# A change to a kernel

A Trainium2 kernel in raw Bass. Each change is traced through the code before it is run; then its result is given, and at the end why.

## The inputs

From the reference program:

~~~python
D_MODEL = 1024
BATCH = 1
SEQ = 1024
DEPTH = 2
CHUNK = 64
N_MEM = 256
EPS = 1e-6
A_HEADS = 8
A_HEAD_DIM = 64
A_WIDTH = A_HEADS * A_HEAD_DIM
IDX_HEADS = 4
IDX_DIM = 64
TOPK_MAX = 256
Q_BLOCK = 128
S5_WIDTH = D_MODEL - A_WIDTH
S5_GROUP = 16
S5_GROUPS = S5_WIDTH // S5_GROUP
S5_STATE = 64
CONV_WIDTH = 3
X_HEADS = 4
X_HEAD_DIM = 128
X_WIDTH = X_HEADS * X_HEAD_DIM
D_FF = 2816
N_EVEN = (DEPTH + 1) // 2
N_ODD = DEPTH // 2
EVEN_SPLIT_SIZES = (A_WIDTH, A_HEAD_DIM, A_HEAD_DIM, IDX_HEADS * IDX_DIM, IDX_DIM, IDX_HEADS, S5_WIDTH)
EVEN_IN = A_WIDTH + 2 * A_HEAD_DIM + IDX_HEADS * IDX_DIM + IDX_DIM + IDX_HEADS + S5_WIDTH
kernel_name = "hybrid_dsa_s5_shortconv_trunk"
~~~

The reference program's inputs, by name, type and shape:

~~~text
x: float32 [1, 1024, 1024]
mem: float32 [1, 256, 1024]
norm_mix: float32 [2, 1024]
norm_x: float32 [2, 1024]
norm_mem: float32 [2, 1024]
norm_ffn: float32 [2, 1024]
even_w_in: float32 [1, 1024, 1476]
even_w_out: float32 [1, 1024, 1024]
a_q_norm: float32 [1, 64]
a_k_norm: float32 [1, 64]
s5_lam_re: float32 [1, 32, 64]
s5_lam_im: float32 [1, 32, 64]
s5_log_step: float32 [1, 32]
s5_b_re: float32 [1, 32, 64, 16]
s5_b_im: float32 [1, 32, 64, 16]
s5_c_re: float32 [1, 32, 16, 64]
s5_c_im: float32 [1, 32, 16, 64]
s5_d: float32 [1, 512]
s5_w_glu: float32 [1, 512, 512]
s5_b_glu: float32 [1, 512]
odd_w_in: float32 [1, 1024, 3072]
odd_conv_w: float32 [1, 3, 1024]
odd_conv_b: float32 [1, 1024]
odd_w_out: float32 [1, 1024, 1024]
x_w_q: float32 [2, 1024, 512]
x_w_kv: float32 [2, 1024, 1024]
x_w_o: float32 [2, 512, 1024]
x_q_norm: float32 [2, 128]
x_k_norm: float32 [2, 128]
f_w_up: float32 [2, 1024, 5632]
f_conv_w: float32 [2, 3, 2816]
f_conv_b: float32 [2, 2816]
f_w_down: float32 [2, 2816, 1024]
~~~

## The kernel

This version passes the check below. Parts that the changes do not touch are left out, as marked.

~~~python
from contextlib import ExitStack
import concourse.bass as bass
from concourse import mybir
F32 = mybir.dt.float32
R32 = mybir.dt.float32r
ACT = mybir.ActivationFunctionType
ALU = mybir.AluOpType
AXX = mybir.AxisListType.X
P = 128
D = 1024
T = 1024
KT = D // P
HALF = 512
NBLK = T // P
CHUNK = 64
TOPK = 256
AH, AD = 8, 64
IH = 4
S5L = 8
NCH = T // S5L
NG, GC, NS = 32, 16, 64
NPR = NG // 2
# ... lines 23 to 26 left out
GRP = 2
# ... lines 28 to 30 left out
NEG = -1.0e30
VW = AD + IH
# ... lines 33 to 36 left out
RAW, WSL = 2, 4
# ... lines 38 to 43 left out
PANEL0, TILE0 = {}, {}
_p = _t = 0
for _n, _a, _b in PHASES:
    PANEL0[_n], TILE0[_n] = _p, _t
    _p += _a
    _t += _b
NPANEL, NTILE = _p, _t
# ... lines 51 to 61 left out
NPAR = _c
# ... lines 63 to 65 left out
    before = NORMS[:NORMS.index(tag)]
# ... lines 67 to 77 left out
def build(nc, A):
    ctx = ExitStack()
    with ctx:
        sems = {}
        def S(name):
            if name not in sems:
                sems[name] = ctx.enter_context(nc.semaphore(name))
            return sems[name]
        base = [16512]
        def region(nbytes):
            at = base[0]
            base[0] += (nbytes + 31) // 32 * 32
            return at
        def at(name, shape, dt, offset):
            return nc.alloc_sbuf_tensor_at(name, shape, dt, offset=offset)
        K = 1024
        oX, oGX, oRAW, oWS, oHID = region(32 * K), region(64 * K), region(RAW * 4 * K), region(WSL * 8 * K), region(32 * K)
        oKV, oR, oSQ = region(8 * K), region(4 * K), region(4 * K)
        oT0 = region(4 * (T + 8))
# ... lines 97 to 103 stand in the diff
        GL = at("GL", [P, KT, T], R32, oGX + 32 * K)
        RAWS = at("RAWS", [P, RAW, 8, P], F32, oRAW)
        WH = at("WH", [P, WSL, 8, P], R32, oWS)
# ... lines 107 to 109 left out
        R = at("R", [P, T], F32, oR)
        SQ = at("SQ", [P, T], F32, oSQ)
        T0 = at("T0", [P, T + 8], F32, oT[0])
        TT = [None] + [at(f"T{i}", [P, T], F32, oT[i]) for i in range(1, 5)]
        PAR = at("PAR", [P, NSMALL], F32, oPAR)
        ident = at("ident", [P, P], F32, oCON)
# ... lines 116 to 118 left out
        rT = at("rT", [P, NBLK], F32, oSM)
        rTa = at("rTa", [P, NBLK], F32, oSM + 32)
        fq = at("fq", [P, 64], F32, oSM + 64)
# ... lines 122 to 127 stand in the diff
        IK = at("IK", [P, T], F32, oHID + 28 * K)
        WVR = at("WVR", [P, 8, VW], F32, oKV)
# ... lines 130 to 168 stand in the diff
        ME = at("ME", [P, KT, M], F32, oHID)
        MH = at("MH", [P, KT, M], R32, oHID + 8 * K)
        ML = at("ML", [P, KT, M], R32, oHID + 16 * K)
# ... lines 172 to 179 left out
        PS = nc.alloc_psum_tensor("PS", [P, 8, HALF], F32)
# ... lines 181 to 183 left out
        def bank2(b):
            return PS[:, b:b + 2, :].rearrange("p a b -> p (a b)")
        def par(name, i=0, w=1):
            c = PCOLS[name]
            return PAR[:, c + i:c + i + w]
        UD = nc.dram_tensor("u_bounce", [NG, GC, S5L, NCH], F32, kind="Internal").ap()
        YD = nc.dram_tensor("y_bounce", [NG, GC, S5L, NCH], F32, kind="Internal").ap()
        mm = nc.tensor.matmul
        block = ctx.enter_context(nc.Block())
        @block.sync
        def _(sp):
# ... lines 195 to 208 left out
        def _(pool):
# ... lines 210 to 224 left out
            g.tensor_copy(WVH[:], WVR[:]).then_inc(S("wv_hi"), 1)
            pool.wait_ge(S("wv_hi"), 1)
            g.tensor_tensor(WVL[:], WVR[:], WVH[:].bitcast(F32), ALU.subtract).then_inc(S("wv"), 1)
            def split(n, s):
                r = s % RAW
                g.tensor_copy(WH[:, s, :, :], RAWS[:, r, :, :]).then_inc(S("ws_hi"), 1)
                pool.wait_ge(S("ws_hi"), n + 1)
                g.tensor_tensor(WL[:, s, :, :], RAWS[:, r, :, :], WH[:, s, :, :].bitcast(F32),
# ... lines 233 to 252 stand in the diff
                pe.wait_ge(S("ws_full"), it + (n + 1))
            def open_acc(t, it=0):
                if not (isinstance(it, int) and t + it < 2):
                    pe.wait_ge(S("acc_free"), it + (t - 1))
# ... lines 257 to 271 left out
                pe.sem_inc(S("ws_free"), 1)
# ... lines 273 to 277 left out
            def norm_b(tag):
                pe.wait_ge(S("diag"), norm_base("diag", tag) + 1)
                for h in range(2):
# ... lines 281 to 286 stand in the diff
            for m in range(12):
                open_panel(n0 + m)
                gemm(n0 + m, t0 + m, GH, GL,
                     ready=(lambda k: pe.wait_ge(S("gx"), k + 1)) if m == 0 else None)
                pe.wait_ge(S("acc_full"), t0 + m + 1)
                done_panel()
                if m == 0:
# ... lines 294 to 320 stand in the diff
                    b = 4 + q
# ... lines 322 to 328 stand in the diff
                    ins.then_inc(S("wt_full"), 1)
            pe.wait_ge(S("cp_ready"), 1)
            for rnd in range(2):
                for q in range(4):
                    e, half = q // 2, q % 2
                    pe.wait_ge(S("wt_evac"), 5 + q) if rnd == 0 else pe.wait_ge(S("ks_evac"), q + 1)
                    for j in range(4):
                        pr = rnd * 8 + half * 4 + j
                        rows = slice(e * 64, e * 64 + 64)
# ... lines 338 to 356 left out
            for rnd in range(2):
                for q in range(4):
# ... lines 359 to 361 left out
                    for j in range(4):
                        pr = rnd * 8 + half * 4 + j
                        gidx = 2 * pr + e
                        rows = slice(e * 64, e * 64 + 64)
# ... lines 366 to 373 left out
            for m in range(4):
                if m % 2 == 0:
                    open_panel(n0 + m // 2)
                gemm(n0 + m // 2, t0 + m, GH, GL, kt=4, k0=4 * (m % 2))
                if m % 2:
# ... lines 379 to 441 stand in the diff
            for m in range(8):
                open_panel(n0 + m)
                gemm(n0 + m, t0 + m, GH, GL)
                pe.wait_ge(S("acc_full"), t0 + m + 1)
# ... lines 446 to 595 left out
        def _(act):
            a = nc.scalar
            def gx(tag, k, n=None):
# ... lines 599 to 604 left out
                else:
                    if k >= 3:
                        act.wait_ge(S("sqa"), norm_base("sqa", tag) + k - 2)
                    a.activation(TT[2 + k % 2][:], X[:, k, :], ACT.Square).then_inc(S("sqt"), 1)
            def norm(tag, both=True):
                act.wait_ge(S("na"), norm_base("na", tag) + 1)
                act.wait_ge(S("con"), 8)
                a.activation(rTa[:], PS[:, 4, 0:NBLK], ACT.Sqrt, bias=epsc[:, 0:1], scale=1.0 / D).then_inc(S("rta"), 1)
                if both:
                    act.wait_ge(S("nb"), norm_base("nb", tag) + 1)
                    a.activation(R[:], bank2(5), ACT.Copy).then_inc(S("R"), 1)
# ... lines 616 to 621 stand in the diff
                    act.wait_ge(S("q_ms"), j - 1)
                else:
                    act.wait_ge(S("sqa"), KT - 1)
                a.activation(TT[2 + j % 2][:], Q[:, j, :], ACT.Square).then_inc(S("q_sq"), 1)
            act.wait_ge(S("k_copy"), 1)
            act.wait_ge(S("q_ms"), 4)
            a.activation(TT[2][:], KK[:], ACT.Square).then_inc(S("k_sq"), 1)
            act.wait_ge(S("k_ms"), 1)
# ... lines 630 to 643 stand in the diff
            a.activation(SV[:, 3, :], SV[:, 1, :], ACT.Exp).then_inc(S("mag"), 1)
            a.activation(SV[:, 4, :], SV[:, 1, :], ACT.Exp, scale=float(S5L)).then_inc(S("mag"), 1)
# ... lines 646 to 652 stand in the diff
                    a.activation(dst[:, 4 * q:4 * q + 4, :].rearrange("p a b -> p (a b)"), PS[:, 4 + q, :],
                                 ACT.Copy).then_inc(S("wt_evac"), 1)
# ... lines 655 to 673 left out
            for s in range(S5L):
                act.dma_start(YD[:, :, s, :].rearrange("g c j -> c g j"), YS[s * GC:(s + 1) * GC, :, :]).then_inc(S("y_out"), 16)
            act.wait_ge(S("y_out"), 8 * 16)
            act.dma_start(YT[:], YD.rearrange("(a g) c s j -> (g c) a s j", a=4)).then_inc(S("yt_in"), 16)
            act.wait_ge(S("yt_in"), 16)
            for m in range(4):
                a.activation(YB[:, m, :].rearrange("p (j s) -> p s j", s=S5L), YT[:, m, :, :],
                             ACT.Gelu_apprx_tanh).then_inc(S("yb_gelu"), 1)
                act.wait_ge(S("yb_gelu"), m + 1)
# ... lines 683 to 715 stand in the diff
                act.wait_ge(S("me_ss"), 1 * l + 1)
                a.activation(MR[:, 1, :], PS[:, 7, 0:M], ACT.Sqrt, bias=epsc[:, 0:1], scale=1.0 / D).then_inc(S("me_rms"), 1)
                for k in range(KT):
                    act.wait_ge(S("me_n"), 8 * l + k + 1)
                    a.activation(MH[:, k, :], ME[:, k, :], ACT.Copy).then_inc(S("mh"), 1)
                act.wait_ge(S("xk_raw"), 1 * l + 1)
                a.activation(TT[4][:], XKt[:].rearrange("p a b -> p (a b)"), ACT.Square).then_inc(S("xk_sq"), 1)
# ... lines 723 to 733 left out
                for b in range(NBLK):
# ... lines 735 to 737 left out
                    for h in range(XH):
                        ins = a.activation(XP[b % 2][:, h, :], PS[:, 4 + h // 2, (h % 2) * M:(h % 2 + 1) * M], ACT.Exp,
                                           bias=sm1[:, h:h + 1], scale=fq[:, b * 4 + h:b * 4 + h + 1],
                                           accum_out=sm2[:, h:h + 1])
# ... lines 742 to 751 left out
            def grouped(tag, l, ngrp, nxt):
                hid = S("hh")
                norm(GROUPED_NORM[tag])
                def tile(f, cnt, j, it=0):
                    c = it + cnt
                    if tag == "odd":
                        w2, bias = par("ocw", 16 + f), par("ocb", f)
                    else:
                        c0, c1 = PCOLS[f"fcw{l}"] + 2 * FT, PCOLS[f"fcb{l}"]
                        if isinstance(f, int):
                            w2, bias = PAR[:, c0 + f:c0 + f + 1], PAR[:, c1 + f:c1 + f + 1]
                        else:
                            w2, bias = PAR[:, bass.ds(f + c0, 1)], PAR[:, bass.ds(f + c1, 1)]
# ... lines 765 to 796 left out
            grouped("mlp1", 1, NGRP, None)
            for k in range(KT):
# ... lines 799 to 806 stand in the diff
            chain = [0]
            def link(ins):
                chain[0] += 1
                ins.then_inc(S("dve_chain"), 1)
                dve.wait_ge(S("dve_chain"), chain[0])
# ... lines 812 to 840 left out
            dve.wait_ge(S("R"), 1)
            def evac(t, it=0):
# ... lines 843 to 889 stand in the diff
            sv = lambda i: SV[:, i, :]
            mul = lambda o, x, y: link(v.tensor_tensor(o, x, y, ALU.mult))
            add = lambda o, x, y: link(v.tensor_tensor(o, x, y, ALU.add))
# ... lines 893 to 965 left out
                w *= 2
# ... lines 967 to 974 stand in the diff
            ktmp = TM[0:GC, 0:4, :].rearrange("p a (b c) -> p (a b) c", c=GC)
            link(v.tensor_tensor(ktmp, ident[0:GC, 0:GC].rearrange("p (o c) -> p o c", o=1).broadcast_to(dsh),
                                 S5P[0:GC, od:od + NG].rearrange("p (g o) -> p g o", o=1).broadcast_to(dsh), ALU.mult))
            link(v.tensor_tensor(KS[:, :, 0:GC], KS[:, :, 0:GC], ktmp, ALU.add))
            dve.sem_inc(S("ks_d"), 1)
# ... lines 980 to 990 left out
            for gg in (GR, GI):
                link(v.tensor_tensor_scan(f2(gg), f2(D0), f2(gg), 0.0, ALU.mult, ALU.add))
            cmul(f2(HR), f2(HI), f2(GR), f2(GI), f2(TBR), f2(TBI), f2(TM))
            dve.sem_inc(S("h_ready"), 1)
# ... lines 995 to 1068 stand in the diff
                dve.wait_ge(S("acc_free"), t0)
                for m in range(KT):
                    p = evac(t0 + m)
                    v.tensor_tensor(X[:, m, :], X[:, m, :], p, ALU.add).then_inc(S("x"), 1)
                    dve.wait_ge(S("x"), norm_base("x", tag) + m + 1)
                    dve.sem_inc(S("acc_free"), 1)
# ... lines 1075 to 1084 left out
                dve.sem_inc(S("acc_free"), 1)
# ... lines 1086 to 1111 left out
                    dve.sem_inc(S("acc_free"), 1)
# ... lines 1113 to 1115 left out
                dve.sem_inc(S("acc_free"), 1)
# ... lines 1117 to 1127 left out
                    dve.sem_inc(S("acc_free"), 1)
# ... lines 1129 to 1174 left out
                        v.tensor_tensor(TT[3][:], p, TT[4][:], ALU.mult).then_inc(S("acc_free"), 1)
# ... lines 1176 to 1181 left out
                    dve.sem_inc(S("acc_free"), 1)
# ... lines 1183 to 1187 left out
                    v.tensor_tensor(TT[2][:], p, R[:], ALU.mult).then_inc(S("acc_free"), 1)
# ... lines 1189 to 1199 left out
                        v.tensor_tensor(X[:, m, :], X[:, m, :], p, ALU.add).then_inc(S("acc_free"), 1)
# ... lines 1201 to 1234 left out
def kernel(**inputs):
# ... lines 1236 to 1239 left out
    I = {k: np.ascontiguousarray(a) for k, a in inputs.items()}
# ... lines 1241 to 1244 left out
    def full(w):
        panels.extend(tiles(w))
    def packed(w, per):
        t = tiles(w)
        for i in range(0, t.shape[0], per):
            panels.append(t[i:i + per].transpose(1, 0, 2, 3).reshape(P, 8, P))
    w = I["even_w_in"][0]
    q, kk, v, iq, ik, iw, u = (w[:, a:b] for a, b in zip(
        (0, 512, 576, 640, 896, 960, 964), (512, 576, 640, 896, 960, 964, 1476)))
    full(np.concatenate([q, kk, kk, iq, ik, ik, u], axis=1))
    wv = np.concatenate([v, iw], axis=1).reshape(KT, P, VW).transpose(1, 0, 2)
    packed(I["s5_w_glu"][0], 2)
    full(I["even_w_out"][0])
    def cross(l):
        wk, wvv = I["x_w_kv"][l][:, :512], I["x_w_kv"][l][:, 512:]
        full(wk)
# ... lines 1261 to 1285 left out
    par = np.zeros((P, NPAR), np.float32)
    def put(name, a):
        par[:a.shape[0], PCOLS[name]:PCOLS[name] + a.shape[1]] = a
    col = lambda a: a.reshape(-1, P).T
# ... lines 1290 to 1296 left out
    put("aq", np.tile(I["a_q_norm"][0], 2)[:, None])
    put("ak", np.tile(I["a_k_norm"][0], 2)[:, None])
# ... lines 1299 to 1324 left out
~~~

## The check

Each version is built for the chip and then run in the instruction-level simulator with its race detector on. The run must end, and the outputs must be finite and agree with the reference within bounds. A version can fail by a data race, a semaphore race, a deadlock, NaN or inf, wrong values, a read of memory that it has not written, or a refusal by the build. The simulator fills memory that was never written with NaN and refuses most reads of bytes that still belong to an earlier tile.

## Change 1, to the kernel above

~~~diff
--- before.py
+++ after.py
@@ -97,7 +97,7 @@
         oT = [oT0] + [region(4 * K) for _ in range(4)]
         oPAR = region(4 * NSMALL)
         oCON = region(4 * (P * 3 + 8))
-        oSM = region(4 * (8 + 8 + 64 + 64 + 8 + 8))
+        oSM = region(4 * (8 + 8 + 64 + 64 + 8 + 8 + 4 * 8))
         assert base[0] <= 229344, base[0]
         X = at("X", [P, KT, T], F32, oX)
         GH = at("GH", [P, KT, T], R32, oGX)
@@ -122,6 +122,11 @@
         fqa = at("fqa", [P, 64], F32, oSM + 64 + 256)
         sm1 = at("sm1", [P, 8], F32, oSM + 64 + 512)
         sm2 = at("sm2", [P, 8], F32, oSM + 64 + 544)
+        I32 = mybir.dt.int32
+        cnt = at("cnt", [P, 8], F32, oSM + 64 + 576)
+        thr = at("thr", [P, 8], I32, oSM + 64 + 608)
+        cand = at("cand", [P, 8], I32, oSM + 64 + 640)
+        bit = at("bit", [P, 8], I32, oSM + 64 + 672)
         Q = at("Q", [P, 4, T], F32, oHID)
         KK = at("KK", [P, T], F32, oHID + 16 * K)
         IQ = at("IQ", [P, 2, T], F32, oHID + 20 * K)
@@ -130,39 +135,41 @@
         WVH = at("WVH", [P, 8, VW], R32, oKV + 2176)
         WVL = at("WVL", [P, 8, VW], R32, oKV + 2 * 2176)
         VV = at("VV", [P, NBLK, VW], F32, oR + 4608)
-        SC = at("SC", [P, T], F32, oX)
-        WK = at("WK", [P, T], F32, oX + 4 * K)
-        BI = at("BI", [P, T], F32, oX + 8 * K)
-        EQ = at("EQ", [P, T], F32, oX + 12 * K)
-        PF = at("PF", [P, T], F32, oX + 16 * K)
-        RL = at("RL", [P, 2, T], F32, oX + 20 * K)
+        SC, o = {}, oX
+        for b in range(TOPK // P, NBLK):
+            SC[b] = at(f"SC{b}", [P, (b + 1) * P], F32, o)
+            o += 4 * (b + 1) * P
+        RL = at("RL", [P, 2, T], F32, o)
+        BI = [at(f"BI{i}", [P, T], F32, o + i * 4 * K) for i in range(2)]
+        PF = at("PF", [P, T], F32, o + 8 * K)
         MS = [at(f"MS{i}", [P, T], F32, oT[1 + i]) for i in range(2)]
         PP = [at(f"PP{i}", [P, T], F32, oT[3 + i]) for i in range(2)]
         PT = [at(f"PT{i}", [P, T], F32, [oKV, oKV + 4 * K][i]) for i in range(2)]
-        UP = at("UP", [P, 4, S5L, NCH], F32, oX)
-        US = at("US", [P, NG, NCH], F32, oX + 16 * K)
+        UP = [at(f"UP{i}", [P, S5L, NCH], F32, oT[1 + 3 * i]) for i in range(2)]
+        US = at("US", [P, NG, NCH], F32, oGX)
         S5P = at("S5P", [P, NPAR - NSMALL], F32, oR)
-        CPR = at("CPR", [P, NPR, 9, GC], F32, oGX)
-        CPI = at("CPI", [P, NPR, 9, GC], F32, oGX + 9216)
-        WR = at("WR", [P, NPR, S5L, GC], F32, oGX + 18432)
-        WI = at("WI", [P, NPR, S5L, GC], F32, oGX + 18432 + 8 * K)
-        WTR = at("WTR", [P, NPR, P], F32, oX)
-        WTI = at("WTI", [P, NPR, P], F32, oX + 8 * K)
-        MM = at("MM", [P, NG, P], F32, oGX + 18432)
-        KS = at("KS", [GC, NG, P], F32, oGX + 34816)
-        GR = at("GR", [P, NPR, NCH], F32, oGX + 34816)
-        GI = at("GI", [P, NPR, NCH], F32, oGX + 34816 + 8 * K)
-        TM = at("TM", [P, NPR, NCH], F32, oGX + 51200)
-        PW = at("PW", [P, 2, 9, NPR], F32, oGX + 59392)
-        SV = at("SV", [P, 24, NPR], F32, oGX + 59392 + 1152)
+        WR = at("WR", [P, NPR, S5L, GC], F32, oGX + 16 * K)
+        WI = at("WI", [P, NPR, S5L, GC], F32, oGX + 24 * K)
+        MM = at("MM", [P, NG, P], F32, oGX + 16 * K)
+        WTR = at("WTR", [P, NPR, P], F32, oGX + 32 * K)
+        WTI = at("WTI", [P, NPR, P], F32, oGX + 40 * K)
+        HR = at("HR", [P, NPR, NCH], F32, oGX + 32 * K)
+        HI = at("HI", [P, NPR, NCH], F32, oGX + 40 * K)
+        YT = at("YT", [P, 4, S5L, NCH], F32, oGX + 32 * K)
+        KS = at("KS", [GC, NG, P], F32, oGX + 48 * K)
+        GR = at("GR", [P, NPR, NCH], F32, oGX + 48 * K)
+        GI = at("GI", [P, NPR, NCH], F32, oGX + 56 * K)
+        YS = at("YS", [P, NG, NCH], F32, oGX + 48 * K)
+        CPR = at("CPR", [P, NPR, 9, GC], F32, oWS)
+        CPI = at("CPI", [P, NPR, 9, GC], F32, oWS + 9216)
+        TM = at("TM", [P, NPR, NCH], F32, oWS + 18432)
+        PW = at("PW", [P, 2, 9, NPR], F32, oWS + 26624)
+        SV = at("SV", [P, 24, NPR], F32, oWS + 27776)
         TBR = at("TBR", [P, NPR, NCH], F32, oT[1])
         TBI = at("TBI", [P, NPR, NCH], F32, oT[3])
         D0 = at("D0", [P, NPR, NCH], F32, oKV)
-        HR = at("HR", [P, NPR, NCH], F32, oX)
-        HI = at("HI", [P, NPR, NCH], F32, oX + 8 * K)
-        YS = at("YS", [P, NG, NCH], F32, oGX + 34816)
-        YT = at("YT", [P, 4, S5L, NCH], F32, oX)
-        YB = at("YB", [P, 4, T], F32, oX + 16 * K)
+        YB = at("YB", [P, 4, T], F32, oT[1])
+        ZT = [at(f"ZT{i}", [P, T], F32, oKV + i * 4 * K) for i in range(2)]
         BBR = at("BBR", [P, NPR, GC], F32, oT[0])
         BBI = at("BBI", [P, NPR, GC], F32, oT[0] + 1024)
         BT = at("BT", [P, NPR, GC], F32, oT[0] + 2048)
@@ -233,20 +240,26 @@
                                 ALU.subtract).then_inc(S("ws_full"), 1)
                 pool.wait_ge(S("ws_full"), n + 1)
                 pool.sem_inc(S("raw_free"), 1)
-            for n in range(WSL):
+            def split_alone(n):
                 pool.wait_ge(S(f"raw_full{n % RAW}"), 16 * (n // RAW + 1))
-                split(n, n)
-            last = NPANEL - NPANEL % WSL
-            with pool.Fori(WSL, last, WSL) as i:
+                if n >= WSL:
+                    pool.wait_ge(S("ws_free"), n - WSL + 1)
+                split(n, n % WSL)
+            nin = PANEL0["glu"]
+            for n in range(nin):
+                split_alone(n)
+            pool.wait_ge(S("wt_full"), 8)
+            g.memset(MM[:], 0.0).then_inc(S("mm_zero"), 1)
+            pool.wait_ge(S("ring_back"), 1)
+            last = NPANEL - (NPANEL - nin) % WSL
+            with pool.Fori(nin, last, WSL) as i:
                 for s in range(WSL):
                     pool.wait_ge(S(f"raw_full{s % RAW}"), i * (16 // RAW) + 16 * (s // RAW + 1))
                     pool.wait_ge(S("ws_free"), i + (s - WSL + 1))
                     pool.sem_inc(S("split_begun"), 1)
                     split(i + s, s)
             for n in range(last, NPANEL):
-                pool.wait_ge(S(f"raw_full{n % RAW}"), 16 * (n // RAW + 1))
-                pool.wait_ge(S("ws_free"), n - WSL + 1)
-                split(n, n % WSL)
+                split_alone(n)
         @block.tensor
         def _(pe):
             def open_panel(n, it=0):
@@ -281,6 +294,31 @@
                     ins = mm(PS[:, 5 + h, :], ones[:], TT[4][:, h * HALF:(h + 1) * HALF], start=True, stop=True)
                 ins.then_inc(S("nb"), 1)
             pe.sem_inc(S("used"), 1)
+            NIB = NBLK - TOPK // P
+            def values():
+                pe.wait_ge(S("wv"), 1)
+                for b in range(NBLK):
+                    for k in range(KT):
+                        for x, w in ((GH, WVH), (GL, WVH), (GH, WVL)):
+                            ins = mm(PS[:, 5 + b // 4, (b % 4) * VW:(b % 4 + 1) * VW], x[:, k, b * P:(b + 1) * P],
+                                     w[:, k, :], start=(k == 0 and w is WVH and x is GH),
+                                     stop=(k == KT - 1 and w is WVL))
+                ins.then_inc(S("vw_full"), 1)
+            def indexer():
+                for b in range(NBLK - NIB, NBLK):
+                    n = (b + 1) * P
+                    for h in range(IH):
+                        rows = slice((h % 2) * 64, (h % 2) * 64 + 64)
+                        ib = (b - (NBLK - NIB)) * IH + h
+                        if ib >= 2:
+                            pe.wait_ge(S("rl"), ib - 1)
+                        else:
+                            pe.wait_ge(S("v_evac"), 1)
+                        for c in range(0, n, HALF):
+                            w = min(HALF, n - c)
+                            ins = mm(PS[:, 4 + 2 * (h % 2) + c // HALF, 0:w], IQ[rows, h // 2, b * P:n],
+                                     IK[rows, c:c + w], start=True, stop=True)
+                        ins.then_inc(S("ix_full"), 1)
             pe.wait_ge(S("con"), 8)
             pe.wait_ge(S("ones"), 1)
             n0, t0 = PANEL0["in"], TILE0["in"]
@@ -294,27 +332,24 @@
                     norm_a("mix0")
                 if m == 1:
                     norm_b("mix0")
-                if 1 <= m <= 4:
-                    j = m - 1
+                if m == 3:
+                    pe.wait_ge(S("vw_go"), 1)
+                    values()
+                    indexer()
+                if 4 <= m <= 7:
+                    j = m - 4
                     pe.wait_ge(S("q_sq"), j + 1)
+                    if j == 0:
+                        pe.wait_ge(S("rl"), IH * NIB)
                     for b in range(NBLK):
                         ins = mm(PS[:, 7, b * 8 + 2 * j:b * 8 + 2 * j + 2], TT[2 + j % 2][:, b * P:(b + 1) * P],
                                  bones[:, 0:65:64], start=True, stop=True)
                     ins.then_inc(S("q_ms"), 1)
-                if m == 5:
+                if m == 8:
                     pe.wait_ge(S("k_sq"), 1)
                     for h in range(2):
                         ins = mm(PS[:, 5 + h, :], bones[:], TT[2][:, h * HALF:(h + 1) * HALF], start=True, stop=True)
                     ins.then_inc(S("k_ms"), 1)
-            pe.wait_ge(S("wv"), 1)
-            pe.wait_ge(S("k_rms"), 1)
-            for b in range(NBLK):
-                for k in range(KT):
-                    for x, w in ((GH, WVH), (GL, WVH), (GH, WVL)):
-                        ins = mm(PS[:, 5 + b // 4, (b % 4) * VW:(b % 4 + 1) * VW], x[:, k, b * P:(b + 1) * P],
-                                 w[:, k, :], start=(k == 0 and w is WVH and x is GH),
-                                 stop=(k == KT - 1 and w is WVL))
-            ins.then_inc(S("vw_full"), 1)
             pe.wait_ge(S("w_ready"), 1)
             for i, src in enumerate((WR, WI)):
                 for q in range(4):
@@ -322,7 +357,7 @@
                     if i == 1:
                         pe.wait_ge(S("wt_evac"), q + 1)
                     elif q == 0:
-                        pe.wait_ge(S("v_evac"), 1)
+                        pe.wait_ge(S("q_rms"), 1)
                     for j in range(4):
                         ins = nc.tensor.transpose(PS[:, b, j * P:(j + 1) * P],
                                                   src[:, 4 * q + j, :, :].rearrange("p s c -> p (s c)"), ident[:])
@@ -379,63 +414,44 @@
                     pe.wait_ge(S("acc_full"), t0 + m + 1)
                     done_panel()
             pe.wait_ge(S("acc_free"), t0 + 4)
-            for b in range(NBLK):
+            def scores(i):
+                b, h = i // AH, i % AH
                 n = (b + 1) * P
-                qs = slice(b * P, n)
-                if n > TOPK:
-                    for h in range(IH):
-                        rows = slice((h % 2) * 64, (h % 2) * 64 + 64)
-                        ib = (b - 2) * IH + h
-                        bk = 4 + 2 * (h % 2)
-                        if b == 2 and h < 2:
-                            pe.wait_ge(S("ms_full"), AH * b - 1 + h)
-                        elif ib >= 2 and h < 2:
-                            pe.wait_ge(S("ms_full"), AH * b - 1 + h)
-                        else:
-                            pe.wait_ge(S("rl"), ib - 1)
-                        for c in range(0, n, HALF):
-                            w = min(HALF, n - c)
-                            ins = mm(PS[:, bk + c // HALF, 0:w], IQ[rows, h // 2, qs], IK[rows, c:c + w],
-                                     start=True, stop=True)
-                        ins.then_inc(S("ix_full"), 1)
-                def scores(h):
-                    i = b * AH + h
-                    rows = slice((h % 2) * 64, (h % 2) * 64 + 64)
-                    bk = 4 + 2 * (h % 2)
-                    if h < 2 and n > TOPK:
-                        pe.wait_ge(S("rl"), (b - 2) * IH + 3 + h)
-                    elif i >= 2:
-                        pe.wait_ge(S("ms_full"), i - 1)
-                    for c in range(0, n, HALF):
-                        w = min(HALF, n - c)
-                        ins = mm(PS[:, bk + c // HALF, 0:w], Q[rows, h // 2, qs], KK[rows, c:c + w],
-                                 start=True, stop=True)
-                    ins.then_inc(S("s_full"), 1)
-                def turn(h):
-                    i = b * AH + h
-                    pe.wait_ge(S("p_ready"), i + 1)
-                    if i:
-                        pe.wait_ge(S("pt_ready"), i)
-                    for c in range(b + 1):
-                        ins = nc.tensor.transpose(PS[:, c // 4, (c % 4) * P:(c % 4 + 1) * P],
-                                                  PP[i % 2][:, c * P:(c + 1) * P], ident[:])
-                    ins.then_inc(S("t_full"), 1)
-                def weigh(h):
-                    i = b * AH + h
-                    pe.wait_ge(S("pt_ready"), i + 1)
-                    if h == 0 and b >= 2:
-                        pe.wait_ge(S("ya"), b - 1)
-                    for c in range(b + 1):
-                        ins = mm(PS[(h % 2) * 64:(h % 2) * 64 + 64, 2 + b % 2, (h // 2) * P:(h // 2 + 1) * P],
-                                 VV[:, c, 0:AD], PT[i % 2][:, c * P:(c + 1) * P], start=(c == 0), stop=(c == b))
-                    ins.then_inc(S("o_full"), 1)
-                scores(0)
-                scores(1)
-                for h in range(AH):
-                    turn(h)
-                    if h + 2 < AH:
-                        scores(h + 2)
-                    weigh(h)
+                rows = slice((h % 2) * 64, (h % 2) * 64 + 64)
+                bk = 4 + 2 * (h % 2)
+                if i >= 2:
+                    pe.wait_ge(S("ms_full"), i - 1)
+                for c in range(0, n, HALF):
+                    w = min(HALF, n - c)
+                    ins = mm(PS[:, bk + c // HALF, 0:w], Q[rows, h // 2, b * P:n], KK[rows, c:c + w],
+                             start=True, stop=True)
+                ins.then_inc(S("s_full"), 1)
+            def turn(i):
+                pe.wait_ge(S("p_ready"), i + 1)
+                if i:
+                    pe.wait_ge(S("pt_ready"), i)
+                for c in range(i // AH + 1):
+                    ins = nc.tensor.transpose(PS[:, c // 4, (c % 4) * P:(c % 4 + 1) * P],
+                                              PP[i % 2][:, c * P:(c + 1) * P], ident[:])
+                ins.then_inc(S("t_full"), 1)
+            def weigh(i):
+                b, h = i // AH, i % AH
+                pe.wait_ge(S("pt_ready"), i + 1)
+                if h == 0 and b >= 2:
+                    pe.wait_ge(S("ya"), b - 1)
+                for c in range(b + 1):
+                    ins = mm(PS[(h % 2) * 64:(h % 2) * 64 + 64, 2 + b % 2, (h // 2) * P:(h // 2 + 1) * P],
+                             VV[:, c, 0:AD], PT[i % 2][:, c * P:(c + 1) * P], start=(c == 0), stop=(c == b))
+                ins.then_inc(S("o_full"), 1)
+            scores(0)
+            scores(1)
+            for i in range(NBLK * AH):
+                turn(i)
+                if i + 2 < NBLK * AH:
+                    scores(i + 2)
+                if i:
+                    weigh(i - 1)
+            weigh(NBLK * AH - 1)
             n0, t0 = PANEL0["out"], TILE0["out"]
             pe.wait_ge(S("ya"), NBLK)
             pe.wait_ge(S("yb"), 4)
@@ -616,6 +632,14 @@
             for k in range(KT):
                 gx("mix0", k)
             norm("mix0")
+            for b in range(TOPK // P, NBLK):
+                n = (b + 1) * P
+                for h in range(IH):
+                    ib = (b - TOPK // P) * IH + h
+                    act.wait_ge(S("ix_full"), ib + 1)
+                    if ib >= 2:
+                        act.wait_ge(S("sc"), ib - 1)
+                    a.activation(RL[:, h % 2, 0:n], bank2(4 + 2 * (h % 2))[:, 0:n], ACT.Relu).then_inc(S("rl"), 1)
             for j in range(4):
                 act.wait_ge(S("q_copy"), j + 1)
                 if j >= 2:
@@ -630,14 +654,16 @@
             a.activation(TT[3][:], bank2(5), ACT.Sqrt, bias=epsc[:, 0:1], scale=1.0 / AD).then_inc(S("k_rms"), 1)
             act.wait_ge(S("q_var"), 1)
             a.activation(fqa[:], fq[:], ACT.Sqrt, bias=epsc[:, 0:1], scale=1.0 / AD).then_inc(S("q_rms"), 1)
-            act.wait_ge(S("u_evac"), 4)
+            for m in range(4):
+                act.wait_ge(S("u_evac"), m + 1)
+                act.dma_start(UD[8 * m:8 * (m + 1)].rearrange("g c s j -> (g c) s j"), UP[m % 2][:]).then_inc(S(f"u_out{m % 2}"), 16)
             act.dma_start(S5P[:], A["par"][:, NSMALL:NPAR]).then_inc(S("s5p"), 16)
-            act.dma_start(UD.rearrange("(a g) c s j -> (g c) a s j", a=4), UP[:]).then_inc(S("u_out"), 16)
-            act.wait_ge(S("u_out"), 16)
+            act.wait_ge(S("u_out0"), 32)
+            act.wait_ge(S("u_out1"), 32)
+            act.wait_ge(S("acc_full"), TILE0["in"] + 12)
             for s in range(S5L):
                 act.dma_start(US[s * GC:(s + 1) * GC, :, :], UD[:, :, s, :].rearrange("g c j -> c g j")).then_inc(S("us_in"), 16)
             act.wait_ge(S("s5p"), 16)
-            act.wait_ge(S("v_evac"), 1)
             o = PCOLS["lstep"] - NSMALL
             a.activation(SV[:, 0, :], S5P[:, o:o + NPR], ACT.Exp).then_inc(S("delta"), 1)
             act.wait_ge(S("logmag"), 1)
@@ -646,7 +672,6 @@
             act.wait_ge(S("angle"), 1)
             a.activation(SV[:, 8, :], SV[:, 5, :], ACT.Sin).then_inc(S("sincos"), 1)
             a.activation(SV[:, 9, :], SV[:, 7, :], ACT.Sin).then_inc(S("sincos"), 1)
-            act.wait_ge(S("us_in"), 8 * 16)
             for i, dst in enumerate((WTR, WTI)):
                 for q in range(4):
                     act.wait_ge(S("wt_full"), 4 * i + q + 1)
@@ -683,33 +708,34 @@
                 a.activation(GH[:, m, :], YB[:, m, :], ACT.Copy).then_inc(S("yb_hi"), 1)
             for m in range(4):
                 act.wait_ge(S("glu_evac"), m + 1)
-                a.activation(TT[1 + m % 2][:], TT[1 + m % 2][:], ACT.Sigmoid, bias=par("bglu", m)).then_inc(S("glu_sig"), 1)
+                a.activation(ZT[m % 2][:], ZT[m % 2][:], ACT.Sigmoid, bias=par("bglu", m)).then_inc(S("glu_sig"), 1)
                 act.wait_ge(S("glu_z"), m + 1)
-                a.activation(GH[:, 4 + m, :], TT[1 + m % 2][:], ACT.Copy).then_inc(S("z_hi"), 1)
-            for b in range(NBLK):
-                n = (b + 1) * P
-                if n > TOPK:
-                    for h in range(IH):
-                        ib = (b - 2) * IH + h
-                        act.wait_ge(S("ix_full"), ib + 1)
-                        if ib >= 2:
-                            act.wait_ge(S("sc"), ib - 1)
-                        a.activation(RL[:, h % 2, 0:n], bank2(4 + 2 * (h % 2))[:, 0:n], ACT.Relu).then_inc(S("rl"), 1)
-                for h in range(AH):
-                    i = b * AH + h
-                    act.wait_ge(S("nmax"), i + 1)
-                    if i >= 2:
-                        act.wait_ge(S("t_full"), i - 1)
-                    a.activation(PP[i % 2][:, 0:n], MS[i % 2][:, 0:n], ACT.Exp, bias=sm1[:, 2 + i % 2:3 + i % 2],
-                                 scale=fq[:, b * 8 + h:b * 8 + h + 1],
-                                 accum_out=sm1[:, 4 + i % 2:5 + i % 2]).then_inc(S("p_exp"), 1)
-                    act.wait_ge(S("t_full"), i + 1)
-                    if i >= 2:
-                        act.wait_ge(S("o_full"), i - 1)
-                    a.activation(PT[i % 2][:, 0:n], bank2(0)[:, 0:n], ACT.Copy).then_inc(S("pt_ready"), 1)
+                a.activation(GH[:, 4 + m, :], ZT[m % 2][:], ACT.Copy).then_inc(S("z_hi"), 1)
+            def exps(i):
+                n = (i // AH + 1) * P
+                act.wait_ge(S("nmax"), i + 1)
+                if i >= 2:
+                    act.wait_ge(S("t_full"), i - 1)
+                a.activation(PP[i % 2][:, 0:n], MS[i % 2][:, 0:n], ACT.Exp, bias=sm1[:, 2 + i % 2:3 + i % 2],
+                             scale=fq[:, i:i + 1], accum_out=sm1[:, 4 + i % 2:5 + i % 2]).then_inc(S("p_exp"), 1)
+            def take_turned(i):
+                n = (i // AH + 1) * P
+                act.wait_ge(S("t_full"), i + 1)
+                if i >= 2:
+                    act.wait_ge(S("o_full"), i - 1)
+                a.activation(PT[i % 2][:, 0:n], bank2(0)[:, 0:n], ACT.Copy).then_inc(S("pt_ready"), 1)
+            def take_block(b):
                 act.wait_ge(S("o_full"), (b + 1) * AH)
                 a.activation(GH[:, 0:4, b * P:(b + 1) * P], PS[:, 2 + b % 2, :].rearrange("p (a b) -> p a b", a=4),
                              ACT.Copy).then_inc(S("ya_hi"), 1)
+            exps(0)
+            for i in range(NBLK * AH):
+                if i + 1 < NBLK * AH:
+                    exps(i + 1)
+                take_turned(i)
+                if i % AH == 1 and i > AH:
+                    take_block(i // AH - 1)
+            take_block(NBLK - 1)
             def cross(l):
                 act.wait_ge(S("me_free"), 1 * l + 1)
                 act.dma_start(ME[:], A["memT"].rearrange("(k p) m -> p k m", p=P)).then_inc(S("me_in"), 16)
@@ -799,8 +825,6 @@
                 act.wait_ge(S("x"), norm_base("x", "end") + k + 1)
                 act.dma_start(A["outT"][k * P:(k + 1) * P, :], X[:, k, :]).then_inc(S("stored"), 16)
             act.wait_ge(S("stored"), 16 * KT)
-            act.wait_ge(S("u_out"), 16)
-            act.wait_ge(S("y_out"), 8 * 16)
         @block.vector
         def _(dve):
             v = nc.vector
@@ -843,47 +867,96 @@
                 dve.wait_ge(S("acc_full"), it + (t + 1))
                 return acc(t)
             t0 = TILE0["in"]
-            for m in range(4):
+            for m in range(2):
                 p = evac(t0 + m)
-                ins = v.tensor_copy(Q[:, m, :], p)
-                ins.then_inc(S("q_copy"), 1)
+                v.tensor_copy(IQ[:, m, :], p).then_inc(S("acc_free"), 1)
+            p = evac(t0 + 2)
+            v.tensor_tensor(IK[:], p, R[:], ALU.mult).then_inc(S("acc_free"), 1)
+            def take_query(m):
+                p = evac(t0 + 3 + m)
+                v.tensor_copy(Q[:, m, :], p).then_inc(S("q_copy"), 1)
                 dve.wait_ge(S("q_copy"), m + 1)
                 dve.sem_inc(S("acc_free"), 1)
-            p = evac(t0 + 4)
+            take_query(0)
+            dve.sem_inc(S("vw_go"), 1)
+            dve.wait_ge(S("vw_full"), 1)
+            for b in range(NBLK):
+                v.tensor_scalar(VV[:, b, :], PS[:, 5 + b // 4, (b % 4) * VW:(b % 4 + 1) * VW], rT[:, b:b + 1], None,
+                                ALU.mult).then_inc(S("vv"), 1)
+            dve.wait_ge(S("vv"), NBLK)
+            dve.wait_ge(S("acc_free"), t0 + 4)
+            dve.sem_inc(S("v_evac"), 1)
+            B0 = TOPK // P
+            for b in range(B0, NBLK):
+                n = (b + 1) * P
+                for h in range(IH):
+                    ib = (b - B0) * IH + h
+                    dve.wait_ge(S("rl"), ib + 1)
+                    iw = VV[:, b, AD + h:AD + h + 1]
+                    if h == 0:
+                        v.tensor_scalar(SC[b][:], RL[:, 0, 0:n], iw, None, ALU.mult).then_inc(S("sc"), 1)
+                    else:
+                        dve.wait_ge(S("sc"), ib)
+                        v.scalar_tensor_tensor(SC[b][:], RL[:, h % 2, 0:n], iw, SC[b][:], ALU.mult,
+                                               ALU.add).then_inc(S("sc"), 1)
+                dve.wait_ge(S("sc"), (b - B0 + 1) * IH)
+                link(v.memset(SC[b][0:CHUNK, n - CHUNK:n], NEG))
+            link(v.memset(cand[:], 0))
+            col = lambda x, b: x[:, b - B0:b - B0 + 1]
+            NB = NBLK - B0
+            def search(r):
+                for b in range(B0, NBLK):
+                    ins = v.tensor_scalar(PF[:, 0:(b + 1) * P], SC[b][:], col(cand, b).bitcast(F32), 0.0, ALU.is_ge,
+                                          ALU.add, accum_out=col(cnt, b))
+                link(ins)
+                if r == 0:
+                    link(v.tensor_scalar(thr[:, 0:NB], cnt[:, 0:NB], TOPK - 0.5, -1.0, ALU.is_lt, ALU.mult))
+                    link(v.tensor_scalar(cand[:, 0:NB], thr[:, 0:NB], 1 << 30, None, ALU.bitwise_xor))
+                    return
+                link(v.tensor_scalar(bit[:, 0:NB], cnt[:, 0:NB], TOPK - 0.5, float(1 << (31 - r)), ALU.is_ge, ALU.mult))
+                if r < 31:
+                    v.scalar_tensor_tensor(cand[:, 0:NB], thr[:, 0:NB], 1 << (30 - r), bit[:, 0:NB], ALU.bitwise_xor,
+                                           ALU.bitwise_xor)
+                link(v.tensor_tensor(thr[:, 0:NB], thr[:, 0:NB], bit[:, 0:NB], ALU.bitwise_xor))
+            step = 0
+            for m in range(1, 4):
+                for _ in range(2):
+                    search(step)
+                    step += 1
+                take_query(m)
+            p = evac(t0 + 7)
             v.tensor_tensor(KK[:], p, R[:], ALU.mult).then_inc(S("k_copy"), 1)
             dve.wait_ge(S("k_copy"), 1)
             dve.sem_inc(S("acc_free"), 1)
-            for m in range(2):
-                p = evac(t0 + 5 + m)
-                v.tensor_copy(IQ[:, m, :], p).then_inc(S("acc_free"), 1)
-            p = evac(t0 + 7)
-            v.tensor_tensor(IK[:], p, R[:], ALU.mult).then_inc(S("acc_free"), 1)
             dve.wait_ge(S("q_ms"), 4)
             r2 = rTa
             link(v.tensor_tensor(r2[:], rT[:], rT[:], ALU.mult))
             bc = lambda x: x[:].rearrange("p (b o) -> p b o", o=1).broadcast_to([P, NBLK, AH])
             f3 = lambda x: x[:].rearrange("p (b h) -> p b h", h=AH)
             v.tensor_tensor(f3(fq), PS[:, 7, 0:64].rearrange("p (b h) -> p b h", h=AH), bc(r2), ALU.mult).then_inc(S("q_var"), 1)
-            dve.wait_ge(S("k_rms"), 1)
-            v.reciprocal(TT[2][:], TT[3][:]).then_inc(S("k_r"), 1)
-            link(v.tensor_tensor(sm1[:, 0:1], par("aq"), par("ak"), ALU.mult))
-            dve.wait_ge(S("k_r"), 1)
-            link(v.scalar_tensor_tensor(KK[:], KK[:], sm1[:, 0:1], TT[2][:], ALU.mult, ALU.mult))
+            for m in range(4):
+                p = evac(t0 + 8 + m)
+                if m == 1:
+                    dve.wait_ge(S("k_rms"), 1)
+                    v.reciprocal(TT[2][:], TT[3][:]).then_inc(S("k_r"), 1)
+                    link(v.tensor_tensor(sm1[:, 0:1], par("aq"), par("ak"), ALU.mult))
+                    dve.wait_ge(S("k_r"), 1)
+                    link(v.scalar_tensor_tensor(KK[:], KK[:], sm1[:, 0:1], TT[2][:], ALU.mult, ALU.mult))
+                if m >= 2:
+                    dve.wait_ge(S(f"u_out{m % 2}"), 16)
+                v.tensor_tensor(UP[m % 2][:].rearrange("p s j -> p j s"), p.rearrange("p (j s) -> p j s", s=S5L),
+                                R[:].rearrange("p (j s) -> p j s", s=S5L), ALU.mult).then_inc(S("u_evac"), 1)
+                dve.wait_ge(S("u_evac"), m + 1)
+                dve.sem_inc(S("acc_free"), 1)
+                for _ in range(2):
+                    search(step)
+                    step += 1
             dve.wait_ge(S("q_rms"), 1)
             link(v.reciprocal(fqa[:], fqa[:]))
             link(v.scalar_tensor_tensor(f3(fq), f3(fqa), AD ** -0.5, bc(rT), ALU.mult, ALU.mult))
-            for m in range(4):
-                p = evac(t0 + 8 + m)
-                v.tensor_tensor(UP[:, m, :, :].rearrange("p s j -> p j s"), p.rearrange("p (j s) -> p j s", s=S5L),
-                                R[:].rearrange("p (j s) -> p j s", s=S5L), ALU.mult).then_inc(S("u_evac"), 1)
-                dve.wait_ge(S("u_evac"), m + 1)
-                dve.sem_inc(S("acc_free"), 1)
-            dve.wait_ge(S("vw_full"), 1)
-            for b in range(NBLK):
-                ins = v.tensor_scalar(VV[:, b, :], PS[:, 5 + b // 4, (b % 4) * VW:(b % 4 + 1) * VW], rT[:, b:b + 1], None, ALU.mult)
-                ins.then_inc(S("vv"), 1)
-            dve.wait_ge(S("vv"), NBLK)
-            dve.sem_inc(S("v_evac"), 1)
+            while step < 32:
+                search(step)
+                step += 1
             dve.wait_ge(S("s5p"), 16)
             sp_ = lambda nm, w: S5P[:, PCOLS[nm] - NSMALL:PCOLS[nm] - NSMALL + w]
             lre, lim = sp_("lre", NPR), sp_("lim", NPR)
@@ -967,8 +1040,6 @@
             link(v.memset(D0[:], 0.0))
             link(v.tensor_tensor(D0[:, :, 1:NCH], D0[:, :, 1:NCH],
                                  sv(4).rearrange("p (n o) -> p n o", o=1).broadcast_to([P, NPR, NCH - 1]), ALU.add))
-            dve.wait_ge(S("wt_full"), 8)
-            v.memset(MM[:], 0.0).then_inc(S("mm_zero"), 1)
             dve.wait_ge(S("ks_evac"), 8)
             od = PCOLS["d"] - NSMALL
             dsh = [GC, NG, GC]
@@ -995,74 +1066,75 @@
             for m in range(4):
                 dve.wait_ge(S("yb_hi"), m + 1)
                 v.tensor_tensor(GL[:, m, :], YB[:, m, :], GH[:, m, :].bitcast(F32), ALU.subtract).then_inc(S("yb_split"), 1)
+            dve.sem_inc(S("ring_back"), 1)
             t0 = TILE0["glu"]
             for m in range(4):
                 p = evac(t0 + m)
+                z = ZT[m % 2]
                 if m >= 2:
                     dve.wait_ge(S("yb"), m - 1)
-                v.tensor_copy(TT[1 + m % 2][:], p).then_inc(S("glu_evac"), 1)
+                v.tensor_copy(z[:], p).then_inc(S("glu_evac"), 1)
                 dve.wait_ge(S("glu_evac"), m + 1)
                 dve.sem_inc(S("acc_free"), 1)
                 dve.wait_ge(S("glu_sig"), m + 1)
-                v.tensor_tensor(TT[1 + m % 2][:], TT[1 + m % 2][:], YB[:, m, :], ALU.mult).then_inc(S("glu_z"), 1)
+                v.tensor_tensor(z[:], z[:], YB[:, m, :], ALU.mult).then_inc(S("glu_z"), 1)
                 dve.wait_ge(S("z_hi"), m + 1)
-                v.tensor_tensor(GL[:, 4 + m, :], TT[1 + m % 2][:], GH[:, 4 + m, :].bitcast(F32), ALU.subtract).then_inc(S("yb"), 1)
-            dve.wait_ge(S("yb"), 4)
-            for b in range(NBLK):
+                v.tensor_tensor(GL[:, 4 + m, :], z[:], GH[:, 4 + m, :].bitcast(F32), ALU.subtract).then_inc(S("yb"), 1)
+            def bias_step(b, k):
                 n = (b + 1) * P
-                sc, wk, bi, eq, pf = (x[:, 0:n] for x in (SC, WK, BI, EQ, PF))
-                if n > TOPK:
-                    for h in range(IH):
-                        ib = (b - 2) * IH + h
-                        dve.wait_ge(S("rl"), ib + 1)
-                        iw = VV[:, b, AD + h:AD + h + 1]
-                        if h == 0:
-                            v.tensor_scalar(sc, RL[:, 0, 0:n], iw, None, ALU.mult).then_inc(S("sc"), 1)
-                        else:
-                            dve.wait_ge(S("sc"), ib)
-                            v.scalar_tensor_tensor(sc, RL[:, h % 2, 0:n], iw, sc, ALU.mult, ALU.add).then_inc(S("sc"), 1)
-                    dve.wait_ge(S("sc"), (b - 1) * IH)
-                    link(v.memset(SC[0:CHUNK, n - CHUNK:n], NEG))
-                    link(v.max(sm2[:], sc))
-                    for r in range(TOPK // 8 - 1):
-                        link(v.match_replace(wk, sm2[:], sc if r == 0 else wk, 2 * NEG))
-                        link(v.max(sm2[:], wk))
-                    thr = sm2[:, 7:8]
-                    link(v.tensor_scalar(eq, sc, thr, 0.0, ALU.is_gt, ALU.add, accum_out=sm1[:, 6:7]))
+                m, pf = BI[b % 2][:, 0:n], PF[:, 0:n]
+                if b < B0:
+                    if k == 0:
+                        link(v.memset(m, 0.0))
+                        link(v.memset(BI[b % 2][0:CHUNK, n - CHUNK:n], NEG))
+                    return
+                sc, t = SC[b][:], col(thr, b).bitcast(F32)
+                if k == 0:
+                    link(v.tensor_scalar(pf, sc, t, 0.0, ALU.is_gt, ALU.add, accum_out=sm1[:, 6:7]))
                     link(v.tensor_scalar(sm1[:, 6:7], sm1[:, 6:7], -1.0, float(TOPK), ALU.mult, ALU.add))
-                    link(v.tensor_scalar(eq, sc, thr, None, ALU.is_equal))
-                    link(v.tensor_tensor_scan(pf, eq, eq, 0.0, ALU.add, ALU.max))
-                    link(v.scalar_tensor_tensor(pf, pf, sm1[:, 6:7], eq, ALU.is_le, ALU.mult))
-                    link(v.scalar_tensor_tensor(bi, sc, thr, pf, ALU.is_gt, ALU.add))
-                    link(v.tensor_scalar(bi, bi, -1.0, -NEG, ALU.add, ALU.mult))
-                else:
-                    link(v.memset(bi, 0.0))
-                    link(v.memset(BI[0:CHUNK, n - CHUNK:n], NEG))
-                def head_max(h):
-                    i = b * AH + h
-                    j = i % 2
-                    dve.wait_ge(S("s_full"), i + 1)
-                    if i >= 2:
-                        dve.wait_ge(S("p_exp"), i - 1)
-                    v.tensor_tensor_reduce(MS[j][:, 0:n], bank2(4 + 2 * (h % 2))[:, 0:n], bi, 1.0, 4 * NEG, ALU.add,
-                                           ALU.max, sm1[:, j:j + 1]).then_inc(S("ms_full"), 1)
-                    dve.wait_ge(S("ms_full"), i + 1)
-                    v.scalar_tensor_tensor(sm1[:, 2 + j:3 + j], sm1[:, j:j + 1], -1.0, fq[:, b * 8 + h:b * 8 + h + 1],
-                                           ALU.mult, ALU.mult).then_inc(S("nmax"), 1)
-                def head_norm(h):
-                    i = b * AH + h
-                    j = i % 2
-                    dve.wait_ge(S("p_exp"), i + 1)
-                    link(v.reciprocal(sm1[:, 4 + j:5 + j], sm1[:, 4 + j:5 + j]))
-                    v.tensor_scalar(PP[j][:, 0:n], PP[j][:, 0:n], sm1[:, 4 + j:5 + j], None, ALU.mult).then_inc(S("p_ready"), 1)
-                head_max(0)
-                for h in range(AH):
-                    if h + 1 < AH:
-                        head_max(h + 1)
-                    head_norm(h)
+                elif k == 1:
+                    link(v.tensor_scalar(m, sc, t, None, ALU.is_equal))
+                elif k == 2:
+                    link(v.tensor_tensor_scan(pf, m, m, 0.0, ALU.add, ALU.max))
+                elif k == 3:
+                    link(v.scalar_tensor_tensor(pf, pf, sm1[:, 6:7], m, ALU.is_le, ALU.mult))
+                elif k == 4:
+                    link(v.scalar_tensor_tensor(m, sc, t, pf, ALU.is_gt, ALU.add))
+                elif k == 5:
+                    link(v.tensor_scalar(m, m, -1.0, -NEG, ALU.add, ALU.mult))
+            def head_max(i):
+                b, h, j = i // AH, i % AH, i % 2
+                n = (b + 1) * P
+                dve.wait_ge(S("s_full"), i + 1)
+                if i >= 2:
+                    dve.wait_ge(S("p_exp"), i - 1)
+                v.tensor_tensor_reduce(MS[j][:, 0:n], bank2(4 + 2 * j)[:, 0:n], BI[b % 2][:, 0:n], 1.0, 4 * NEG, ALU.add,
+                                       ALU.max, sm1[:, j:j + 1]).then_inc(S("ms_full"), 1)
+                dve.wait_ge(S("ms_full"), i + 1)
+                v.scalar_tensor_tensor(sm1[:, 2 + j:3 + j], sm1[:, j:j + 1], -1.0, fq[:, i:i + 1],
+                                       ALU.mult, ALU.mult).then_inc(S("nmax"), 1)
+            def head_norm(i):
+                j, n = i % 2, (i // AH + 1) * P
+                dve.wait_ge(S("p_exp"), i + 1)
+                link(v.reciprocal(sm1[:, 4 + j:5 + j], sm1[:, 4 + j:5 + j]))
+                v.tensor_scalar(PP[j][:, 0:n], PP[j][:, 0:n], sm1[:, 4 + j:5 + j], None, ALU.mult).then_inc(S("p_ready"), 1)
+            def split_block(b):
                 dve.wait_ge(S("ya_hi"), b + 1)
                 v.tensor_tensor(GL[:, 0:4, b * P:(b + 1) * P], PS[:, 2 + b % 2, :].rearrange("p (a b) -> p a b", a=4),
                                 GH[:, 0:4, b * P:(b + 1) * P].bitcast(F32), ALU.subtract).then_inc(S("ya"), 1)
+            dve.wait_ge(S("yb"), 4)
+            bias_step(0, 0)
+            head_max(0)
+            for i in range(NBLK * AH):
+                b, h = i // AH, i % AH
+                if i + 1 < NBLK * AH:
+                    head_max(i + 1)
+                head_norm(i)
+                if b + 1 < NBLK:
+                    bias_step(b + 1, h)
+                if h == 2 and b:
+                    split_block(b - 1)
+            split_block(NBLK - 1)
             dve.wait_ge(S("ya"), NBLK)
             dve.sem_inc(S("x_free"), 1)
             def residual(t0, tag, add_, split=True):
~~~

### Trace

1. Hunks in order.
 - `oSM` grows; `cnt`, `thr`, `cand`, `bit` are added.
 - The SBUF overlay is redrawn: `SC[b]`, `RL`, `BI`, `PF` in `oX`; `UP` in `oT[1]`, `oT[4]`; S5 tensors in `oGX` and in the weight ring `oWS`; `ZT` in `oKV`.
 - Pool splits `PANEL0["glu"]` panels singly, zeroes `MM`, waits `ring_back`, then loops.
 - PE gets `values()` and `indexer()` at m == 3, q statistics at m 4..7, k statistics at m == 8; the transposes wait on `q_rms`; attention is flattened over i.
 - ACT gets an early relu loop, per-tile `UD` stores on `u_out0/1`, `ZT`, `exps`, `take_turned`, `take_block`.
 - DVE evacuates the "in" tiles in a new order, runs a 32-step bit search, loses the `MM` memset, gains `ring_back`, `bias_step` and `split_block`. No hunk reaches the host function `kernel`.

2. Space. `SC` takes 512·(3+4+5+6+7+8) = 16896 bytes. `RL` takes 8 KiB after it and `PF` ends at 16896 + 12288 = 29184, inside 32 KiB. `BI` lies on `RL`, but `BI` is first written in `bias_step`, long after the last relu read. In `oWS`: 18432 + 8192 + 1152 + 1536 = 29312, inside 32 KiB. `oSM` ends at 64 + 672 + 32 = 768 = 4·192. Bytes from 16512: large regions and `oKV`, `oR`, `oSQ` 188416, T tiles 4128 + 16384, `oCON` 1568, `oSM` 768 give 227776 before `oPAR`. The limit leaves 1568 bytes, so 392 columns; `NSMALL` stands in left-out lines.

3. Pool ring. The "in" phase has 12 panels, so the loop starts at i = 12. At s = 0 the wait is 12·8 + 16 = 112 = 16·(12//2 + 1). The `ws_free` wait is i+s-3 = n-WSL+1, and the slot (12+s)%4 is s. These agree. `split_begun` now counts from panel 12; no printed line waits on it. `MM` lies on `WR`/`WI`; the memset waits `wt_full` 8, which covers PE's eight transpose groups. Whether the `MM` consumers wait on `mm_zero` is in left-out lines.

4. Does the S5 scratch in `oWS` meet live weights? ACT writes `SV` only after `acc_full` reaches `TILE0["in"] + 12`, so the gemms on `WH`/`WL` are over. DVE gets there after `evac(t0 + 11)`. The ring returns through `ring_back`, raised after `yb_split`. This closes.

5. PSUM in the "in" loop. `values()` uses banks 5 and 6 after `vw_go`, past the `R` copy. `indexer()` uses 4,5 / 6,7: ib 0 and 1 wait `v_evac`, ib 2 waits `rl` 1, ib 23 waits `rl` 22. `v_evac` follows `dve.wait_ge(S("acc_free"), t0 + 4)`, so `IQ` and `IK` have landed. Bank 7 statistics at m == 4 wait `rl` 24. Banks 5,6 at m == 8 follow. The transposes wait `q_rms`, which ACT issues after `k_rms` and which waits on DVE's `q_var`. No bank is shared unordered here.

6. Progress. DVE needs `vw_full` while PE is at m == 3, and from DVE PE needs only `vw_go`, already raised. ACT's relu waits `sc`, which DVE supplies without a further tile. PE at m == 5 needs `q_sq` 2, hence tile 4, which it has produced. No cycle appears.

7. `UP` stores. `UP[0]` is refilled at m = 2 after `u_out0` >= 16; the second store on `u_out0` is issued only after `u_evac` 3. Thus the 16 belongs to the first store alone. `u_out1` is alike. ACT takes 32 on both before reading `UD`.

8. Search arithmetic. With count below 256 at zero, `thr` is -1, all ones, and `cand` becomes 0xBFFFFFFF. Otherwise `thr` is 0 and `cand` 0x40000000. Step r tests bit 31-r and prepares bit 30-r; r = 31 ends at bit 0. For negatives, clearing a bit raises the value, so xor serves both signs. The first 64 rows of block 2 have 320 valid keys, so the threshold stays above `NEG`. Steps run 6 + 8 + 18 = 32.

9. Are the unlinked DVE instructions a race? The count instructions of one step all write `PF`, and only the last is linked. `cand` is written unlinked, then `thr` is written and linked, and `cand` is read after that wait. The Trainium skill, in "PSUM — Partial Sum Buffer", calls the VectorE queue strict FIFO, and "VectorE: DVE Perf Modes" warns that a same-engine read-after-write needs a semaphore or an intervening DVE op. The read of `cand` has both. `PF` is not read in the search. A detector that objects to the repeated `PF` write remains a small risk.

10. S5 and GLU overlays. `US` lands on `GH` after all 12 tiles. `YT[:, m]` shares bytes with `GL[:, m]`, which is written only after `yb_hi` m+1, behind the Gelu read of that m. `YB` lies on `TBR`/`TBI`, last read in the `cmul` before `h_ready`. `ZT` on `D0` follows the scans. These close.

11. Attention. At i = 7 DVE calls `head_max(8)`, which reads `BI[1]`; `bias_step(1, 0..5)` ran at i = 0..5. At i = 9 ACT runs `take_block(0)`, needing `o_full` 8 from `weigh(7)` in PE's i = 8 trip. At i = 10 `split_block(0)` waits `ya_hi` 1. `weigh(16)` waits `ya` 1. The last `take_block(7)` follows `weigh(63)`. This closes.

12. Which weights feed each tile? PE still calls `gemm(n0 + m, t0 + m, GH, GL, ...)` with m ascending. The host line is `full(np.concatenate([q, kk, kk, iq, ik, ik, u], axis=1))`, with widths 512, 64+64, 256, 64+64, 512. Hence tiles 0-3 are q, 4 is kk doubled, 5-6 are iq, 7 is ik doubled, 8-11 are u. The old DVE order matched: `Q` from m = 0..3, `KK` from `t0 + 4`, `IQ` from `t0 + 5 + m`, `IK` from `t0 + 7`.

13. The new DVE order is `v.tensor_copy(IQ[:, m, :], p)` for tiles 0 and 1, `IK` from `evac(t0 + 2)`, `Q` from `evac(t0 + 3 + m)` and `KK` from `evac(t0 + 7)`. That expects iq, ik, q, kk. Could another line permute the panels? `full` only extends `panels` in the order of `tiles(w)`, and no hunk changes the concatenation. The inner lines of the weight DMA are left out, but they are unchanged and served the old order.

14. Consequence: `IQ` holds q heads 0-3, `IK` holds q heads 4-5, `Q` holds q heads 6-7, then kk, then iq, and `KK` holds the index key. Only u, v and iw are right. Shapes and all semaphore counts fit, and every value is finite, so the run reaches the comparison with a wrong attention branch.

15. Ranking: the unchanged host order against the new tile order corrupts attention on every schedule. The repeated `PF` writes and the unseen `mm_zero` and `split_begun` users are only possible faults. The forecast is a run that ends with finite but wrong outputs.

Verdict before the run: it gives wrong values (chance of passing: 4 in 100).

### Result

The version failed with a data race.

~~~text
RaceCondition: Single-core race (core 0)
WRITE(PF_96) without proper synchronization with prior op WRITE(PF_96) which is DVE instruction #61, but this WRITE is only synchronized with DVE instructions through #60.
Prior Instruction I-10075 : DVE TensorScalarPtr wait:S[dve_chain]>=7 out=[dt.float32@PF_96_set:[[1024, 128], [1, 384]], dt.float32@cnt_75_set:[[8, 128], [1, 1]]] in=[dt.float32@SC2_87_set:[[384, 128], [1, 384]], dt.float32@cand_77_set:[[8, 128], [1, 1]], 0] op0=AluOpType.is_ge reverse0=False op1=AluOpType.add reverse1=False apply_transpose=False is_tensor_scalar_addr=False is_scalar_tensor_tensor=False is_tensor_tensor_scan=False negate_second_output=False 
Current Instruction I-10076 : DVE TensorScalarPtr out=[dt.float32@PF_96_set:[[1024, 128], [1, 512]], dt.float32@cnt_75_set+1:[[8, 128], [1, 1]]] in=[dt.float32@SC3_88_set:[[512, 128], [1, 512]], dt.float32@cand_77_set+1:[[8, 128], [1, 1]], 0] op0=AluOpType.is_ge reverse0=False op1=AluOpType.add reverse1=False apply_transpose=False is_tensor_scalar_addr=False is_scalar_tensor_tensor=False is_tensor_tensor_scan=False negate_second_output=False 
~~~

## Trying a fix

Step 9 named this hazard: `PF_96`, written by #61, is rewritten by I-10076, synchronized only through #60. Each `search` count needs its own `link`; the unlinked `cand` update needs one before `thr` is overwritten. Steps 12 to 14 name a second fault: the host panels need the new tile order.

~~~diff
--- before.py
+++ after.py
@@ -907,7 +907,6 @@
             def search(r):
                 for b in range(B0, NBLK):
-                    ins = v.tensor_scalar(PF[:, 0:(b + 1) * P], SC[b][:], col(cand, b).bitcast(F32), 0.0, ALU.is_ge,
-                                          ALU.add, accum_out=col(cnt, b))
-                link(ins)
+                    link(v.tensor_scalar(PF[:, 0:(b + 1) * P], SC[b][:], col(cand, b).bitcast(F32), 0.0, ALU.is_ge,
+                                         ALU.add, accum_out=col(cnt, b)))
                 if r == 0:
                     link(v.tensor_scalar(thr[:, 0:NB], cnt[:, 0:NB], TOPK - 0.5, -1.0, ALU.is_lt, ALU.mult))
@@ -916,6 +915,6 @@
                 link(v.tensor_scalar(bit[:, 0:NB], cnt[:, 0:NB], TOPK - 0.5, float(1 << (31 - r)), ALU.is_ge, ALU.mult))
                 if r < 31:
-                    v.scalar_tensor_tensor(cand[:, 0:NB], thr[:, 0:NB], 1 << (30 - r), bit[:, 0:NB], ALU.bitwise_xor,
-                                           ALU.bitwise_xor)
+                    link(v.scalar_tensor_tensor(cand[:, 0:NB], thr[:, 0:NB], 1 << (30 - r), bit[:, 0:NB], ALU.bitwise_xor,
+                                                ALU.bitwise_xor))
                 link(v.tensor_tensor(thr[:, 0:NB], thr[:, 0:NB], bit[:, 0:NB], ALU.bitwise_xor))
             step = 0
@@ -1324,5 +1323,5 @@
     q, kk, v, iq, ik, iw, u = (w[:, a:b] for a, b in zip(
         (0, 512, 576, 640, 896, 960, 964), (512, 576, 640, 896, 960, 964, 1476)))
-    full(np.concatenate([q, kk, kk, iq, ik, ik, u], axis=1))
+    full(np.concatenate([iq, ik, ik, q, kk, kk, u], axis=1))
     wv = np.concatenate([v, iw], axis=1).reshape(KT, P, VW).transpose(1, 0, 2)
     packed(I["s5_w_glu"][0], 2)
~~~

Every scratch write now waits for the one before it, and `cand` has finished reading `thr` before `thr` changes. `link` keeps its own count, so no other semaphore moves. The host order gives iq two tiles, ik one, q four, kk one and u four, still 12 panels. The remaining risk is what the first fault hid: left-out users of `split_begun`, `mm_zero` and `us_in`, or the integer operations of the search. Chance of passing: 76 in 100.

The patched version passed the check.

The run confirms that the version with both faults mended passes; it was not run on a chip. It does not test the host order or the `cand` link alone. The six count links cure the `PF` race but give up issuing a step's counts with one wait. "The unlinked `cand` update needs one" is not shown: no message named the read of `thr` by the `cand` update and the write of `thr` after it, and the next `link` already precedes the first read of `cand`. That extra link orders more than the message asks. The left-out users are guesses, marked as a risk.

## Why change 1 failed

The message gives the rule: two DVE writes of the same bytes need synchronization, even in queue order. Before the change, each write to `eq`, `wk` and `pf` in the selection went through `link`, so the next writer always waited.

The second fault has its own rule: tile m takes its meaning from the host's panel order, so the order in which DVE takes the tiles and the concatenation must change together.

On a chip this pair is likely harmless (not run): `search` uses only `cnt`, and `bias_step` rewrites `PF` at `k == 0` before reading it. The order of the discarded writes cannot alter a result.

The trace in hindsight. Step 9 went wrong. It saw that the six count instructions "all write `PF`, and only the last is linked", then leaned on "`PF` is not read in the search" and the strict FIFO queue, and left the repeated write as "a small risk". That weighed a write after a write as if only a read after a write mattered, and took queue order for completion order. The printed code pointed the other way: a wait, through `link` or through another semaphore, follows nearly every printed DVE write whose bytes are touched again, including `link(v.memset(m, 0.0))` before an overlapping memset. The pair sits in straight-line code, so step 15 was wrong to call it "only possible" and rank it below the values. The statement in step 14 that the run reaches the comparison, and the forecast in step 15 of a run that ends, were false for the same reason.

Steps 12 to 14 found a second fault that is real by the code, apart from that statement about the run. The patched version mends it on the host line. The race stopped the first run, so the wrong values were never seen.

To carry over. When a loop of VectorE instructions in raw Bass discards its main output into one scratch buffer and only the last is waited on, check write against write as well as read after write: this race detector flags overlapping VectorE writes with no wait or explicit drain between them, even on one queue and even if nobody reads the bytes.
